# Two-layer trunk of gated FFNs, attention plus state-space mixing, cross-attention

A Trainium2 kernel in Tile, and a series of changes to it. Each change is traced through the code, then its result is given.

The kernel runs two layers, each with a gated FFN, a mixer that joins attention and an eight-group state-space part, cross-attention to a memory, and a second FFN. Weights arrive in the order of `PLAN` through three `raw` buffers and five `wh`/`wl` pairs, and the large products are three F32R matmuls over high and low parts. Background work is written as generators which `tick` advances between foreground matmuls, using modelled engine clocks to choose the order of emission. PSUM banks are handed out by `bank` and returned by `give` once their readers have been emitted. The `t2` tiles have no such guard: they share 28 slots, which Tile assigns at first writes and frees after last uses, reads or writes, and Tile also places the semaphores.

## The inputs

The reference program's inputs, by name, type and shape:

~~~text
x: float32 [1, 256, 1024]
mem: float32 [1, 256, 1024]
norm_g: float32 [2, 8, 1024]
ffn1_gate: float32 [2, 1024, 2816]
ffn1_up: float32 [2, 1024, 2816]
ffn1_down: float32 [2, 2816, 1024]
w_in: float32 [2, 1024, 12832]
b_gate: float32 [2, 2048]
conv_w: float32 [2, 4, 4096]
conv_b: float32 [2, 4096]
dt_bias: float32 [2, 32]
a_log: float32 [2, 32]
d_skip: float32 [2, 32]
ssd_norm_g: float32 [2, 2048]
w_att_out: float32 [2, 512, 1024]
w_ssd_out: float32 [2, 2048, 1024]
w_o: float32 [2, 1024, 1024]
mem_norm_g: float32 [2, 1024]
xa_wq: float32 [2, 1024, 1024]
xa_wk: float32 [2, 1024, 1024]
xa_wv: float32 [2, 1024, 1024]
xa_wo: float32 [2, 1024, 1024]
ffn2_gate: float32 [2, 1024, 2816]
ffn2_up: float32 [2, 1024, 2816]
ffn2_down: float32 [2, 2816, 1024]
~~~

## The kernel

This version passes the check below. Parts that the changes do not touch are left out, as marked.

~~~python
import math
from contextlib import ExitStack
import concourse.bass as bass
import concourse.tile as tile
from concourse import mybir
from concourse._compat import with_exitstack
F32 = mybir.dt.float32
F32R = mybir.dt.float32r
I32 = mybir.dt.int32
AF = mybir.ActivationFunctionType
ALU = mybir.AluOpType
AX = mybir.AxisListType
DEPTH = 2
D = 1024
S = 256
KB = D // 128
FF_UNITS = 2816 // 256
GROUPS = 8
EPS = 1e-6
BIG = 1e30
RAW = 3
NBUF = 5
NT2 = 28
NT1 = 4
SPLIT = 4
FF_TOK = 2
MARGIN = 300
AHEAD = 700
SLACK = 180
LAT_A = 130
LAT_V = 120
LAT_P = 200
LAT_B = 60
URGENT = 14
def ffn_plan(name, l):
    p = [(name + m, l, i) for m in ("_gate", "_up") for i in range(FF_TOK)]
    for j in range(FF_TOK, FF_UNITS):
        p += [(name + "_gate", l, j), (name + "_up", l, j)]
        if j == FF_TOK:
            p += [(name + "_down", l, i) for i in range(FF_TOK - 1)]
        if FF_TOK <= j <= FF_UNITS - SPLIT:
            p.append((name + "_down", l, j - 1))
    return p + [(name + "_down", l, FF_UNITS - SPLIT + i) for i in range(SPLIT)]
def plan():
    p = []
    for l in range(DEPTH):
        p += ffn_plan("ffn1", l)
        p += [("dtv", l, 0), ("dtv", l, 1)] + [("vw", l, i) for i in (0, 1)]
        p += [("q", l, 2 * g) for g in range(3)] + [("k", l, 2 * g) for g in range(3)]
        p += [("v", l, 0), ("vw", l, 2), ("vw", l, 3)]
        p += [("q", l, 2 * g + 1) for g in range(3)] + [("k", l, 2 * g + 1) for g in range(3)]
        p += [("gate0", l, u) for u in range(4)] + [("gate1", l, u) for u in range(2)]
        for g in range(GROUPS):
            p.append(("bc", l, g))
            if g >= 2:
                p.append(("ssd_out", l, g - 2))
            p.append(("xs", l, g))
            if g == 1:
                p += [("att_out", l, 0), ("att_out", l, 1)]
            if g % 2 == 0:
                p += [("z", l, g), ("z", l, g + 1)]
            if g == 3:
                p += [("gate1", l, 2), ("gate1", l, 3)]
        p += [("ssd_out", l, 6)] + [("xa_wk", l, u) for u in range(3)]
        p += [("ssd_out", l, 7), ("xa_wk", l, 3), ("xa_wv", l, 0), ("xa_wv", l, 1)] + [("w_o", l, u) for u in range(4)]
        p += [("xa_wv", l, 2), ("xa_wv", l, 3)] + [("xa_wq", l, u) for u in range(4)]
        p += [("xa_wo", l, u) for u in range(4)]
        p += ffn_plan("ffn2", l)
    return p
PLAN = plan()
WIDE = ("vw", "gate0", "gate1", "z", "xa_wv")
def wide(name, i):
    return name in WIDE or name.endswith(("_gate", "_up")) and i < FF_TOK
@with_exitstack
def tile_trunk(ctx: ExitStack, tc: tile.TileContext, x, mem, gains, hparams, chparams, b_gate, wts, out):
    nc = tc.nc
    pool = lambda name, bufs, **kw: ctx.enter_context(tc.tile_pool(name=name, bufs=bufs, **kw))
    const = pool("const", 1)
    prm = pool("prm", 1)
    wp = pool("wp", 1)
    xtp = pool("xtp", 8)
    gp = pool("gp", 2)
    btp = pool("btp", 2)
    t2p = pool("t2p", NT2)
    t1p = pool("t1p", NT1)
    sm = pool("sm", 2)
    psum = pool("psum", 2, space=bass.MemoryType.PSUM)
# ... lines 88 to 90 left out
    def t2(name, shape=(128, 2, 256), dt=F32):
        return t2p.tile(list(shape), dt, name=name, tag="t2")
    def t1(name, shape=(128, 256), dt=F32):
        return t1p.tile(list(shape), dt, name=name, tag="t1")
    def bt(name, shape, dt=F32):
        return btp.tile(list(shape), dt, name=name, tag=f"bt{shape[1]}")
    def small(name, shape, bufs=2):
        return sm.tile(list(shape), F32, name=name, tag=name, bufs=bufs)
    clk = {"PE": 0.0, "DVE": 0.0, "ACT": 0.0, "POOL": 0.0, "DMA": 0.0, "SP": 0.0}
    avail = {}
    last_read = {}
    bank_use = {}
    patterns = {}
    def cells(ap):
        dims = tuple(tuple(d) for d in ap.ap)
        off = ap.offset % dims[0][0] if dims[0][0] else ap.offset
        key = (off, dims[1:])
        if key not in patterns:
            at = {off}
            for step, n in dims[1:]:
                at = {a + step * i for a in at for i in range(n if step else 1)}
            patterns[key] = frozenset(a // 64 for a in at)
        name = ap.tensor.name
        return [(name, c) for c in patterns[key]]
    size = lambda ap: math.prod(d[1] for d in list(ap.ap)[1:])
    scalars = lambda ins: sum(size(i) == 1 for i in ins[1:])
    in_psum = lambda ap: ap.tensor.name in tag_of
    def pe_cost(op, out, ins, k):
        m, n = size(ins[0]), size(ins[1])
        if op == "transpose":
            return 109
        if ins[0].dtype == F32R:
            return n / 2.4 + 13.4
        if m == 64 or out.ap[0][1] == 64 or list(ins[0].ap)[0][1] == 64:
            return 2 * n / 2.4 + 15
        return 2 * max(112, 2 * n / 2.4 + 3)
    table = ["Exp"]
    TABLES = {AF.Silu: "Silu", AF.Exp: "Exp", AF.Tanh: "Exp", AF.Ln: "Ln"}
    def act_cost(op, out, ins, k):
        f = k["func"]
        t = 0
        if f in TABLES and TABLES[f] != table[0]:
            table[0] = TABLES[f]
            t = 1280
        n = 0.836 * size(out) + (50 if in_psum(ins[0]) else 93)
        return t + n + 93 * ("accum_out" in k) + 93 * scalars(ins)
    def dve_cost(op, out, ins, k):
        per = 6.2 if op == "reciprocal" else 0.52 if op == "tensor_scalar" and not in_psum(ins[0]) else 1.04
        return 70 + per * size(ins[0]) + 60 * scalars(ins)
    def pool_cost(op, out, ins, k):
        if k.get("op") == ALU.pow:
            return 580 * size(out)
        return max(475 + 70 * min(size(out) - 1, 2), 300 + 3.5 * size(out))
    def dma_cost(op, out, ins, k):
        return 4 * 128 * size(out) / 360
    now = lambda: clk["PE"]
    class Engine:
        def __init__(self, name, eng, cost, lat, ahead, slack):
            self.fetch = 1100 if name == "DMA" else 0
            self.name, self.eng, self.cost, self.lat, self.ahead, self.slack = name, eng, cost, lat, ahead, slack
        def io(self, a, k):
            outs = [k["out"]] if "out" in k else [a[0]]
            if "accum_out" in k:
                outs.append(k["accum_out"])
            ins = [v for v in a[0 if "out" in k else 1:] if isinstance(v, bass.AP)]
            ins += [v for n, v in k.items() if n not in ("out", "accum_out") and isinstance(v, bass.AP)]
            return outs, ins
        def at(self, ins):
            t = max((avail.get(c, 0) for ap in ins for c in cells(ap)), default=0)
            return max([t] + [self.bank(ap) for ap in ins])
        def bank(self, ap):
            who, end = bank_use.get(ap.tensor.name, (self.name, 0))
            return 0 if who == self.name else end + LAT_B
        def ok(self, *a, **k):
            outs, ins = self.io(a, k)
            c = now() if self.name == "DMA" else clk[self.name]
            return c <= now() + self.ahead and self.at(ins) <= max(c, now()) + self.slack
        def do(self, what, *a, **k):
            outs, ins = self.io(a, k)
            if self.name == "ACT":
                k2 = dict(k, func=a[2])
            else:
                k2 = k
            start = max(clk[self.name], self.at(ins), self.bank(outs[0]), now() + self.fetch)
            end = start + self.cost(what, outs[0], ins, k2)
            clk[self.name] = end
            for o in outs:
                for c in cells(o):
                    avail[c] = end + self.lat
            for ap in outs + ins:
                if in_psum(ap):
                    bank_use[ap.tensor.name] = (self.name, end)
            for i in ins:
                last_read[i.tensor.name] = max(last_read.get(i.tensor.name, 0), end)
            return getattr(self.eng, what)(*a, **k)
        def __call__(self, what, *a, **k):
            while not self.ok(*a, **k):
                yield
            self.do(what, *a, **k)
    PE = Engine("PE", nc.tensor, pe_cost, LAT_P, 0, -MARGIN)
    ACT = Engine("ACT", nc.scalar, act_cost, LAT_A, AHEAD, SLACK)
    DVE = Engine("DVE", nc.vector, dve_cost, LAT_V, AHEAD, SLACK)
    POOL = Engine("POOL", nc.gpsimd, pool_cost, 60, AHEAD, SLACK)
    DMA = Engine("DMA", nc.sync, dma_cost, 1900, 1e9, 0)
    slots = {"ps": [0.0] * 2, "un": [0.0] * 2, "acc": [0.0] * 4}
    tag_of = {}
    def has(tag, n=1):
        return sum(t <= now() for t in slots[tag]) >= n
    def bank(tag, name, shape):
        assert slots[tag], tag
        slots[tag].remove(min(slots[tag]))
        p = (accp if tag == "acc" else psum).tile(list(shape), F32, name=name, tag=tag)
        tag_of[p.tensor.name] = tag
        return p
    def give(p):
        slots[tag_of[p.tensor.name]].append(last_read[p.tensor.name] + 100)
    def ps(name, shape=(128, 2, 256)):
        return bank("ps", name, shape)
    def un(name, shape=(128, 2, 256)):
        while not has("un"):
            idle()
        return bank("un", name, shape)
    def acc_tile(name):
        return bank("acc", name, (128, 512))
    tasks = []
    def spawn(gen):
        tasks.append(gen)
        return gen
    def tick():
        if 8 * (st["dve"] - 2 * st["got"]) + max(0, 16 - st["pos"]) < URGENT:
            feed()
        for t in list(tasks):
            try:
                next(t)
            except StopIteration:
                tasks.remove(t)
        feed()
    stuck = [0]
    def idle():
        t = now()
        tick()
        if now() == t:
            clk["PE"] += 50
            stuck[0] += 1
            if stuck[0] > 2000:
                raise RuntimeError(f"the schedule is stuck: {[t.__name__ for t in tasks]}")
        else:
            stuck[0] = 0
    def until(t):
        while t in tasks:
            idle()
    h = [const.tile([128, D], F32, name=f"h{t}") for t in range(2)]
    for c in (slice(0, 512), slice(512, 1024)):
        DMA.do("dma_start", h[0][:, c], x[:128, c])
    def gain(ap):
        g = gp.tile([128, D], F32, name="gain")
        DMA.do("dma_start", g, ap.partition_broadcast(128))
        return g
    first_gain = gain(gains[0, 0])
    ii = sm.tile([128, 128], I32, name="ii", bufs=1)
    nc.gpsimd.iota(ii, pattern=[[1, 128]], base=0, channel_multiplier=-1)
    ident = const.tile([128, 128], F32, name="ident")
    nc.vector.tensor_scalar(ident, ii, 0.0, None, op0=ALU.is_equal)
    causal = const.tile([128, 128], F32, name="causal")
    nc.vector.tensor_scalar(causal, ii, 0.0, None, op0=ALU.is_ge)
    after = const.tile([128, 128], F32, name="after")
    nc.vector.tensor_scalar(after, ii, 0.0, None, op0=ALU.is_lt)
    nhalf = const.tile([128, 1], F32, name="nhalf")
# ... lines 259 to 264 left out
    def half(i):
        u, a = divmod(i, 2)
        n = 1152 if PLAN[u][0] == "dtv" else 2048
        return u, a, n, slice(a * n // 2, (a + 1) * n // 2)
    def feed():
# ... lines 270 to 280 left out
        while st["act"] < st["dma"] and st["act"] // 2 < st["freed"] + NBUF:
# ... lines 282 to 284 left out
            if a == 0:
                units[u] = (wp.tile([128, 2048], F32R, name="wh", bufs=NBUF),
                            wp.tile([128, 2048], F32R, name="wl", bufs=NBUF))
# ... lines 288 to 291 left out
        while st["dma"] < total and raw_free and raw_free[0] <= now():
            raw_free.pop(0)
            u, a, n, s = half(st["dma"])
            raw = wp.tile([128, 1024], F32, name="raw", bufs=RAW)[:, :n // 2]
            DMA.do("dma_start", raw, wts[u][:, s])
            raws[st["dma"]] = raw
            st["dma"] += 1
    def get(name, l, i):
        u = st["got"]
        assert PLAN[u] == (name, l, i), (PLAN[u], name, l, i)
        st["got"] += 1
        st["pos"] = 0
        while u not in units:
            assert u < st["freed"] + NBUF, "weights"
            idle()
        wh, wl = units[u]
        k, n = dict(dtv=(4, 1152)).get(name, (2 if name in ROWS else 4 if wide(name, i) else KB, 2048))
        v = lambda w: w[:, :n].rearrange("p (k c) -> p k c", k=k)
        return v(wh), v(wl), u
    def drop(w):
        order_freed.add(w[2])
        while st["freed"] in order_freed:
            order_freed.remove(st["freed"])
            st["freed"] += 1
    def wait(*aps, tag="ps", n=1):
        while not has(tag, n) or PE.at(aps) + MARGIN > now():
            yield
    def split(hi, lo, src):
        yield from ACT("activation", hi, src, AF.Copy)
        yield from DVE("tensor_sub", lo, src, hi.bitcast(F32))
    def mm1(o, a, b, start, stop):
        if not start and o.ap[-1][1] == 512:
            tick()
        while PE.at((a, b)) > now():
            idle()
        PE.do("matmul", o, a, b, start=start, stop=stop)
    def mm3(o, a, b, start, stop):
        tick()
        st["pos"] += 1
        mm1(o, a[0], b[0], start, False)
        mm1(o, a[0], b[1], False, False)
        mm1(o, a[1], b[0], False, stop)
    def mm3t(o, a, b, start, stop):
        yield from PE("matmul", o, a[0], b[0], start=start, stop=False)
        yield from PE("matmul", o, a[0], b[1], start=False, stop=False)
        yield from PE("matmul", o, a[1], b[0], start=False, stop=stop)
    both = lambda p, *ix: (p[0][ix], p[1][ix])
    al = slice(None)
# ... lines 340 to 342 left out
    def xk(xx, k, cols):
        tiles = xx[k // 2]
        return tiles[0][:, k % 2, cols], tiles[1][:, k % 2, cols]
    def wide_pass(o, ws, xx, t):
        for i, w in enumerate(ws):
            tok_major(o, w, xx, t, 4 * i, 4)
    def wide_units(name, l, b, xx, done):
        ws = [get(name, l, 2 * b)]
        for t in range(2):
            p = un(name, (128, 512))
            tok_major(p, ws[0], xx, t, 0, 4)
            if t == 0:
                ws.append(get(name, l, 2 * b + 1))
            else:
                drop(ws[0])
            tok_major(p, ws[1], xx, t, 4, 4)
# ... lines 359 to 361 left out
    def feat_major(o, w, xx):
        for f in range(2):
            for k in range(KB):
                mm3(o[:, f], both(w, al, k, blk(f)), xk(xx, k, al), k == 0, k == KB - 1)
        drop(w)
    def tok_major(o, w, xx, t, k0=0, kn=KB):
        for k in range(k0, k0 + kn):
            mm3(o, xk(xx, k, tok(t)), both(w, al, k - k0, al), k == 0, k == KB - 1)
    def row_mm(acc, w, xx, t, first, last, mid=None):
        for hf in range(2):
            for k in range(2):
                mm3(acc[t][hf], (xx[0][:, k, tok(t)], xx[1][:, k, tok(t)]), both(w, al, k, HV[hf]),
                    first and k == 0, last and k == 1)
            if hf == 0 and mid:
                mid()
    def accs():
        while not has("acc", 4):
            idle()
        return [[acc_tile("acc") for _ in range(2)] for _ in range(2)]
    def split_tiles(name, n=4):
        return [(t2(name + "h", dt=F32R), t2(name + "l", dt=F32R)) for _ in range(n)]
    def x_tiles():
        xx = [tuple(xtp.tile([128, 2, 256], F32R, name="xT" + c, tag="xT") for c in "hl") for _ in range(4)]
        for p in xx:
            for a in p:
                avail.update((c, math.inf) for c in cells(a))
        return xx
    HV = [slice(0, 512), slice(512, 1024)]
    halves = lambda a: lambda hf: a[:, HV[hf]]
    def squares(src, hf, ms):
        junk = t2("junk", (128, 512))
        yield from ACT("activation", junk, src(hf), AF.Square, scale=1.0 / 32, accum_out=ms[:, hf:hf + 1])
    def root(ms):
        r = small("r", [128, 1], 4)
        yield from POOL("tensor_scalar", r, ms[:, 0:1], ms[:, 1:2], EPS, op0=ALU.add, op1=ALU.add)
        yield from POOL("tensor_tensor", r, r, nhalf, op=ALU.pow)
        return r
# ... lines 399 to 413 left out
    def prenorm(xx, src, g, t):
        ms = small("ms", [128, 2], 6)
        for hf in range(2):
            yield from squares(src, hf, ms)
        r = yield from root(ms)
        yield from normed(xx, src, r, g, t)
# ... lines 420 to 462 left out
    def row_units(name, l, n, src, chain):
        acc = accs()
        for i in range(n - SPLIT):
            xx = src(i)
            w = get(name, l, i)
            for t in range(2):
                row_mm(acc, w, xx, t, i == 0, False)
            drop(w)
        m = n - SPLIT
        return row_finish(acc, lambda i: get(name, l, m + i), lambda i: src(m + i), SPLIT, m == 0, chain)
    def ffn(name, l, xx, ready, make_chain, early=lambda: None):
        hts = {}
        def act(j, g, u):
            s = t2("silu")
            yield from ACT("activation", s, g, AF.Silu)
            give(g)
            yield from DVE("tensor_mul", s, s, u)
            give(u)
            yield from split(*hts[j], s)
        def gate_tok(res, p):
            s = t2("hm0", (128, 512))
            yield from ACT("activation", s, p, AF.Silu)
            give(p)
            res.append(s)
# ... lines 487 to 499 left out
        def new_h(j):
            hts[j] = (t2("hth", dt=F32R), t2("htl", dt=F32R))
# ... lines 502 to 520 left out
        def down(j):
            until(pend[0])
            until(pend[j])
            w = get(name + "_down", l, j)
            for t in range(2):
                row_mm(acc, w, hts[j], t, j == 0, False)
            drop(w)
# ... lines 528 to 546 left out
        def hidden(i):
            until(pend[m + i])
            return hts[m + i]
        return row_finish(acc, lambda i: get(name + "_down", l, m + i), hidden, SPLIT, False, chain)
    masks = []
    def make_masks():
        for qt in range(2):
            nk = 128 * (qt + 1)
            m = const.tile([128, 3, nk], F32, name=f"mask{qt}")
            it = t2p.tile([128, nk], I32, name="diff", tag="t2")
# ... lines 557 to 562 left out
            for gi, d in ((1, 4), (2, 16)):
                mod = t2p.tile([128, nk], I32, name="mod", tag="t2")
# ... lines 565 to 568 left out
    def load_params(l):
        chp = prm.tile([128, 192], F32, name="chp", bufs=1)
        DMA.do("dma_start", chp, chparams[l])
        hp = prm.tile([128, 3, 32], F32, name="hp", bufs=1)
        DMA.do("dma_start", hp, hparams[l].partition_broadcast(128))
        return chp, hp
    def mix(l, xx, ready, params, kv):
# ... lines 576 to 583 left out
        acsD = dram.tile([32, 256], F32, name="acsD")
        def decays(dt_raw):
# ... lines 586 to 610 left out
            for t in range(2):
                yield from PE("matmul", pa[:, t * 32:t * 32 + 32], causal, a[:, t], start=True, stop=True)
            yield from PE("matmul", pa[:, 64:96], after, a[:, 0], start=True, stop=True)
            for t in range(2):
                yield from PE("matmul", pa[:32, 128 + t * 128:256 + t * 128], a[:, t], causal, start=True, stop=True)
            yield from DVE("tensor_scalar", nacs.rearrange("p t h -> p (t h)"), pa[:, :64], -1.0, None, op0=ALU.mult)
            yield from ACT("activation", ea.rearrange("p t h -> p (t h)"), pa[:, 32:96], AF.Exp)
            acsT = small("acsT", [32, 256], 1)
            yield from DVE("tensor_copy", acsT, pa[:32, 128:384])
            give(pa)
            yield from DMA("dma_start", acsD, acsT)
            while DMA.at((acsD,)) > now():
                yield
        vt = [None] * 6
        def evac_v(i, t, p, a):
            if vt[i] is None:
                vt[i] = t2("v")
            if t is None:
                yield from ACT("activation", vt[i], p, AF.Copy)
            else:
                yield from ACT("activation", vt[i][:, t], p[:, a:a + 256], AF.Copy)
            give(p)
        dt_raw = small("dt_raw", [128, 2, 32], 1)
        def evac_dt(t, p):
            yield from DVE("tensor_copy", dt_raw[:, t], p[:, :32])
            yield from evac_v(0, t, p, 32)
        def evac_vw(a, t, p):
            for h_ in range(2):
                if vt[a + 2 * h_] is None:
                    vt[a + 2 * h_] = t2("v")
                yield from ACT("activation", vt[a + 2 * h_][:, t], p[:, blk2(h_)], AF.Copy)
            give(p)
        wd = {}
        for t in range(2):
            p = un("dtv", (128, 512))
            for i in range(2):
                if t == 0:
                    wd[i] = get("dtv", l, i)
                tok_major(p[:, :288], wd[i], xx, t, 4 * i, 4)
                if t == 1:
# ... lines 651 to 653 left out
            for i in range(2):
                if t == 0:
                    wd[2 + i] = get("vw", l, i)
                tok_major(p, wd[2 + i], xx, t, 4 * i, 4)
                if t == 1:
# ... lines 659 to 661 left out
        def late_v():
            w = get("v", l, 0)
            p = un("v")
            for t in range(2):
                tok_major(p[:, t], w, xx, t)
            drop(w)
            spawn(evac_v(1, None, p, 0))
            wide_units("vw", l, 1, xx, lambda t, p: spawn(evac_vw(3, t, p)))
        qs, ks = [None] * 6, [None] * 6
        def evac_qk(dst, i, p, scale):
            dst[i] = t2("qk")
            yield from ACT("activation", dst[i], p, AF.Copy, scale=scale)
            give(p)
        def qk(o):
            for name, dst, sc in (("q", qs, -0.125), ("k", ks, 1.0)):
                for g in range(3):
                    p = un(name)
                    feat_major(p, get(name, l, 2 * g + o), xx)
                    last = spawn(evac_qk(dst, 2 * g + o, p, sc))
            return last
        att = [None, None]
        p_free = [4]
        def pair(i, prev):
# ... lines 685 to 689 left out
            for qt in range(2):
                nk = 128 * (qt + 1)
                per = 512 // nk if nk == 256 else 3
                msk = masks[qt].rearrange("p g k -> p (g k)")
                mn = [3e38, 3e38]
                for x in range(2):
                    Ps[x].append(bt("P", (128, 3 * nk)))
                for g0 in range(0, 3, per):
                    gs = range(g0, min(3, g0 + per))
                    yield from wait(*[t[i // 2 + 2 * g] for g in gs for t in (qs, ks)], tag="acc", n=2)
                    scs = [acc_tile("sc") for _ in range(2)]
                    for g in gs:
                        for x in range(2):
                            yield from PE("matmul", scs[x][:, (g - g0) * nk:(g - g0 + 1) * nk],
                                          qs[2 * g + i // 2][hbs[x], i % 2, tok(qt)],
                                          ks[2 * g + i // 2][hbs[x], i % 2, :nk], start=True, stop=True)
                    part = slice(g0 * nk, (g0 + len(gs)) * nk)
                    for x in range(2):
                        low = small("mn", [128, 1], 8)
                        yield from DVE("tensor_tensor_reduce", out=Ps[x][qt][:, part], in0=scs[x][:, :len(gs) * nk],
                                       in1=msk[:, part], scale=1.0, scalar=mn[x], op0=ALU.add, op1=ALU.min,
                                       accum_out=low)
                        mn[x] = low
# ... lines 713 to 729 left out
            for g in range(3):
                yield from wait(*Ps[0], *Ps[1], n=2)
                pps, pTs = [ps("pT", (128, 512)) for _ in range(2)], []
                for x in range(2):
                    P0, P1 = Ps[x]
                    yield from PE("transpose", pps[x][:, 0:128], P0[:, blk(g)], ident)
                    yield from PE("transpose", pps[x][:, 128:256], P1[:, g * 256:g * 256 + 128], ident)
                    yield from PE("transpose", pps[x][:, 256:384], P1[:, g * 256 + 128:g * 256 + 256], ident)
                if g == 2:
                    p_free[0] += 4
                for x in range(2):
                    pT = t2("pT", (128, 384))
                    if g == 1:
                        yield from DVE("tensor_copy", pT, pps[x][:, :384])
                    else:
                        yield from ACT("activation", pT, pps[x][:, :384], AF.Copy)
                    give(pps[x])
# ... lines 747 to 749 left out
                for kt, qq in ((0, slice(0, 256)), (1, slice(128, 256))):
                    for x in range(2):
                        hh = 2 * i + x
                        vs = slice((hh % 4) * 64, (hh % 4) * 64 + 64)
                        yield from PE("matmul", po[hbs[x], qq], vv[:, kt, vs], pTs[x][:, :256] if kt == 0 else pTs[x][:, 256:384],
                                      start=g == 0 and kt == 0, stop=g == 2 and kt == 1)
            yield from split(att[i // 2][0][:, i % 2], att[i // 2][1][:, i % 2], po[:, :256])
            give(po)
        def attention(after_q):
            prev = None
            for i in range(4):
                if i % 2 == 0:
                    while after_q[i // 2] is None or after_q[i // 2] in tasks:
                        yield
                    att[i // 2] = split_tiles("att", 1)[0]
                prev = spawn(pair(i, prev))
            while prev in tasks:
                yield
        after_q = [None, None]
        att_task = spawn(attention(after_q))
        after_q[0] = qk(0)
        late_v()
        after_q[1] = qk(1)
        def gate_bias(which):
            bg = gp.tile([128, D], F32, name="gain")
            DMA.do("dma_start", bg, b_gate[l, which].partition_broadcast(128))
            return bg
        def gate_act(p, bg, b, t, res):
            g = t2("gate", (128, 512))
            yield from DVE("tensor_tensor", g, p, bg[:, HV[b]], op=ALU.add)
            give(p)
            yield from ACT("activation", g, g, AF.Tanh, scale=0.5)
            res[t][b] = g
        def gate_block(which, bg, b, res):
            wide_units(f"gate{which}", l, b, xx, lambda t, p: spawn(gate_act(p, bg, b, t, res)))
        m0, g1 = [[None] * 2, [None] * 2], [[None] * 2, [None] * 2]
        bg = gate_bias(0)
        for b in range(2):
            gate_block(0, bg, b, m0)
        bg = gate_bias(1)
        gate_block(1, bg, 0, g1)
        def conv(p, b0, step, res):
            xr, o = t2("raw_xbc"), t2("conv")
            yield from ACT("activation", xr, p, AF.Copy)
            give(p)
            for f in range(2):
                b = b0 + f * step
                yield from DVE("tensor_scalar", o[:, f], xr[:, f], cw[:, b, 3:4], cb[:, b:b + 1], op0=ALU.mult, op1=ALU.add)
            for k in (2, 1, 0):
                for f in range(2):
                    b = b0 + f * step
                    sh = 3 - k
                    yield from DVE("scalar_tensor_tensor", o[:, f, sh:], xr[:, f, :S - sh], cw[:, b, k:k + 1], o[:, f, sh:],
                                                   op0=ALU.mult, op1=ALU.add)
            yield from ACT("activation", o, o, AF.Silu)
            res.append(o)
        def z_gate(p, res):
            zt = t2("zt")
            yield from ACT("activation", zt, p.rearrange("p (g c) -> p g c", g=2), AF.Silu)
            give(p)
            res.append(zt)
        def decay_block(g, W, cbm, rxs, rz):
            h4 = slice(4 * g, 4 * g + 4)
            while decay_task in tasks:
                yield
            for c in range(2):
                ab = t2("ab", (128, 4, 128))
                yield from DMA("dma_start", ab, acsD[h4, tok(c)].partition_broadcast(128))
                W.append(ab)
            for c in range(2):
                for r in range(4):
                    yield from POOL("tensor_scalar", W[c][:, r], W[c][:, r], nacs[:, c, 4 * g + r:4 * g + r + 1], 0.0,
                                 op0=ALU.add, op1=ALU.min)
            while len(rz) < 2 or not rxs:
                yield
            for c in range(2):
# ... lines 826 to 830 left out
        def ssd(g, rBC, rxs, rz, yy):
# ... lines 832 to 838 left out
            BC = rBC[0]
            yield from wait(BC)
            pc = ps("cb", (128, 512))
            for c in range(2):
                yield from PE("matmul", pc[:, blk(c)], BC[:, 0, tok(c)], BC[:, 1, tok(c)], start=True, stop=True)
            yield from PE("transpose", pc[:, 256:384], BC[:, 0, :128], ident)
            cbm = t1("cbm", (128, 2, 128))
            yield from DVE("tensor_tensor", cbm, pc[:, :256].rearrange("p (c l) -> p c l", c=2),
# ... lines 847 to 856 left out
            for c in range(2):
                for f in range(2):
                    yield from PE("transpose", px[:, c, blk(f)], xs[:, f, tok(c)], ident)
            hv = lambda a: a.rearrange("p a (r d) -> p (a r) d", d=64)
            xdt = t2("xdt")
# ... lines 862 to 872 left out
            po, py = ps("yoff"), ps("y")
            yield from PE("matmul", po[:, 0], bT, xdd, start=True, stop=True)
            stt = t1("st")
            yield from ACT("activation", stt, po[:, 0], AF.Copy)
            for c in range(2):
                for r in range(4):
                    yield from PE("matmul", py[:, c, r * 64:r * 64 + 64], W[c][:, r], xdt[:, c, r * 64:r * 64 + 64],
                                 start=True, stop=True)
            yield from PE("matmul", po[:, 1], BC[:, 1, 128:], stt, start=True, stop=True)
            yield from DVE("tensor_tensor", y, py, y, op=ALU.add)
            give(py)
# ... lines 884 to 896 left out
            yield from POOL("tensor_scalar", ms, ms, EPS, None, op0=ALU.add)
            yield from POOL("tensor_tensor", r, ms, nhalf.to_broadcast([128, 2]), op=ALU.pow)
            for c in range(2):
                yield from ACT("activation", y[:, c], y[:, c], AF.Copy, scale=r[:, c:c + 1])
            yield from wait(y)
            pT = ps("yT")
            for f in range(2):
                for c in range(2):
                    yield from PE("transpose", pT[:, f, tok(c)], y[:, c, blk(f)], ident)
            yh, yl = t2("yh", dt=F32R), t2("yl", dt=F32R)
            for f in range(2):
# ... lines 908 to 913 left out
        def group_units(g):
            if g % 2 == 0:
                rzs.append([])
            rBC, rxs, rz, yy = [], [], rzs[-1], []
            task = spawn(ssd(g, rBC, rxs, rz, yy))
            p = un("BC")
            feat_major(p, get("bc", l, g), xx)
            spawn(conv(p, 16 + g, GROUPS, rBC))
            if g >= 2:
                ssd_out(g - 2)
            p = un("xs")
            feat_major(p, get("xs", l, g), xx)
            spawn(conv(p, 2 * g, 1, rxs))
            if g == 1:
                attend()
            if g % 2 == 0:
                wide_units("z", l, g // 2, xx, lambda t, p: spawn(z_gate(p, rz)))
            return task, yy
        ssd_acc = []
        def ssd_out(g):
            until(groups[g][0])
            if not ssd_acc:
                ssd_acc.extend(accs())
            w = get("ssd_out", l, g)
            for t in range(2):
                row_mm(ssd_acc, w, groups[g][1], t, g == 0, False)
            drop(w)
        def merge0(acc):
            for b in range(2):
                for t in range(2):
                    yield from DVE("scalar_tensor_tensor", m0[t][b], m0[t][b], 1.0, acc[t][b], op0=ALU.add, op1=ALU.mult)
                    give(acc[t][b])
        def attend():
            until(att_task)
            acc = accs()
            for i in range(2):
                w = get("att_out", l, i)
                for t in range(2):
                    row_mm(acc, w, att[i], t, i == 0, i == 1)
                drop(w)
            spawn(merge0(acc))
        groups, rzs = [], []
        for g in range(GROUPS):
            groups.append(group_units(g))
            if g == 3:
                gate_block(1, bg, 1, g1)
            if g == 5:
                kv["norm"]()
        ssd_out(6)
        acc = ssd_acc
        for u in range(3):
            kv["key"](u)
        mm = split_tiles("m")
        def merge(t):
            for b in range(2):
                m = t2("m", (128, 512))
                yield from DVE("scalar_tensor_tensor", m, g1[t][b], 1.0, acc[t][b], op0=ALU.add, op1=ALU.mult)
                give(acc[t][b])
                yield from DVE("tensor_tensor", m, m, m0[t][b], op=ALU.add)
                yield from wait(m)
                p = ps("mT", (128, 2, 2, 128))
                for i in range(4):
                    yield from PE("transpose", p[:, i // 2, i % 2], m[:, blk(i)], ident)
                for i in range(2):
                    hi, lo = mm[2 * b + i]
                    yield from ACT("activation", hi[:, :, tok(t)], p[:, i], AF.Copy, scale=0.5)
                    yield from DVE("scalar_tensor_tensor", lo[:, :, tok(t)], p[:, i], 0.5, hi[:, :, tok(t)].bitcast(F32),
                                                   op0=ALU.mult, op1=ALU.subtract)
                give(p)
        until(groups[7][0])
        w = get("ssd_out", l, 7)
        ms = []
        for t in range(2):
# ... lines 987 to 994 left out
    def xattn(l, xx, K, V):
        qh = []
        def evac_q(p):
            hi, lo = t2("xqh", dt=F32R), t2("xql", dt=F32R)
            yield from ACT("activation", hi, p, AF.Copy, scale=-1.0 / 16)
            yield from DVE("scalar_tensor_tensor", lo, p, -1.0 / 16, hi.bitcast(F32), op0=ALU.mult, op1=ALU.subtract)
            give(p)
            qh.append((hi, lo))
        O = [None] * 4
        def head(hd, ev):
# ... lines 1005 to 1011 left out
            mn = small("xmn", [128, 2], 2)
            yield from DVE("tensor_reduce", out=mn, in_=sc, op=ALU.min, axis=AX.X)
            P = t2("xP")
            den = small("xden", [128, 2], 2)
# ... lines 1016 to 1024 left out
            for mt in range(2):
                for qt in range(2):
                    yield from PE("transpose", pT[:, mt, tok(qt)], P[:, qt, blk(mt)], ident)
            ph, pl = t2("ph", dt=F32R), t2("pl", dt=F32R)
            yield from split(ph, pl, pT)
            give(pT)
            while not has("ps") or None in V[hd // 2]:
                yield
            o = ps("xo")
# ... lines 1034 to 1041 left out
        for hd in range(4):
            p = un("xq")
            feat_major(p, get("xa_wq", l, hd), xx)
            heads.append(spawn(head(hd, spawn(evac_q(p)))))
        return O, heads
    feed()
    raw_free.extend([0.0] * (RAW - 1))
    feed()
    DMA.do("dma_start", h[1], x[128:, :])
    xx = x_tiles()
    ready = [spawn(prenorm(xx, halves(h[t]), first_gain, t)) for t in range(2)]
    for l in range(DEPTH):
        xu = x_tiles()
        par = []
        def early():
            if l == 0:
                spawn(make_masks())
            par.append(load_params(l))
        ready = ffn("ffn1", l, xx, ready, lambda: boundary(gains[l, 1], True, gains[l, 2], xu), early)
        K, V, mx = [], {}, []
        def norm_mem():
            g = gain(gains[l, 8])
            mx.extend(split_tiles("mem"))
            for t in range(2):
                m = [t2("mem", (128, 512)) for _ in range(2)]
                for hf in range(2):
                    DMA.do("dma_start", m[hf], mem[t * 128:(t + 1) * 128, HV[hf]])
                yield from prenorm(mx, lambda hf: m[hf], g, t)
        def start_norm():
            kv["task"] = spawn(norm_mem())
        def evac_kv(dst, p):
            hl = (t2("kvh", dt=F32R), t2("kvl", dt=F32R))
            yield from split(*hl, p)
            give(p)
            dst.append(hl)
        def key(hd):
            until(kv["task"])
            p = un("xk")
            feat_major(p, get("xa_wk", l, hd), mx)
            spawn(evac_kv(K, p))
        def evac_v(b, t, p):
            hl = (t2("kvh", (128, 512), F32R), t2("kvl", (128, 512), F32R))
            yield from split(*hl, p)
            give(p)
            V[b][t] = hl
        def value(b):
            V[b] = [None, None]
            wide_units("xa_wv", l, b, mx, lambda t, p: spawn(evac_v(b, t, p)))
# ... lines 1090 to 1097 left out
        def attended(i):
            until(heads[i])
            return O[i]
        ready = row_units("xa_wo", l, 4, attended, chain)
        xx = x_tiles() if l + 1 < DEPTH else None
        ready = ffn("ffn2", l, xf, ready,
                    lambda: boundary(gains[l, 7], True, gains[l + 1, 0] if xx is not None else None, xx))
    for r in ready:
        until(r)
ROWS = ("ffn1_down", "ffn2_down", "att_out", "ssd_out", "w_o", "xa_wo")
def _pack(inputs):
    import numpy as np
    A = {k: np.asarray(v) for k, v in inputs.items()}
    def cols(w):
        f = w.shape[1]
        return w.reshape(8, 128, f // 256, 256).transpose(2, 1, 0, 3).reshape(f // 256, 128, 2048)
    def wide_cols(w):
        b = w.shape[1] // 512
        return w.reshape(2, 4, 128, b, 512).transpose(3, 0, 2, 1, 4).reshape(2 * b, 128, 2048)
    def rows(w):
        k = w.shape[0]
        return w.reshape(k // 256, 2, 128, 1024).transpose(0, 2, 1, 3).reshape(k // 256, 128, 2048)
    chs, packs = [], {}
    for l in range(DEPTH):
# ... lines 1122 to 1130 left out
        B, C = xbc[:, 2048:3072], xbc[:, 3072:]
        dtv = np.concatenate([dt, v[:, :256]], 1).reshape(2, 4, 128, 288).transpose(0, 2, 1, 3).reshape(2, 128, 1152)
        put("dtv", np.concatenate([dtv, np.zeros((2, 128, 2048 - 1152), dtv.dtype)], 2))
        put("v", cols(v[:, 256:512]))
        part = lambda i: v[:, 256 * i:256 * i + 256]
# ... lines 1136 to 1160 left out
_ORDER = ["x", "mem", "gains", "hparams", "chparams", "b_gate", "wts"]
def kernel(**inputs):
# ... lines 1163 to 1168 left out
    for name in _ORDER:
        a = np.ascontiguousarray(packed[name])
        arrays[f"in_{name}"] = a
        args.append(nc.dram_tensor(f"in_{name}", a.shape, mybir.dt.from_np(a.dtype), kind="ExternalInput").ap())
    args.append(nc.dram_tensor("out_h", (S, D), F32, kind="ExternalOutput").ap())
# ... lines 1174 to 1178 left out
~~~

## The check

Each version is built for the chip and then run in the instruction-level simulator with its race detector on. The run must end, and the outputs must be finite and agree with the reference within bounds. A version can fail by a data race (a PSUM bank conflict among them), a semaphore race, a deadlock, NaN or inf, wrong values, a read of memory that it has not written, or a refusal by the build. The simulator fills memory that was never written with NaN and refuses most reads of bytes that still belong to an earlier tile. Tile gives a tile its slot at its first write; tiles of one tag take their slots in the order in which the code first writes them, while other ready work may be reordered; a deadlock over slots is found when the kernel is built.

## Change 1, to the kernel above

~~~diff
--- before.py
+++ after.py
@@ -957,7 +957,7 @@
             groups.append(group_units(g))
             if g == 3:
                 gate_block(1, bg, 1, g1)
-            if g == 5:
+            if g == 4:
                 kv["norm"]()
         ssd_out(6)
         acc = ssd_acc
~~~

The change starts the memory normalisation, `kv["norm"]()`, after group 4 of the group loop in `mix` instead of after group 5. Two things are to be checked: whether the `gain` slot that `norm_mem` takes from `gp` has no reader still to come, and whether the `t2` tiles of `norm_mem`, held until the key and value units, leave the slots that the later groups need to finish.

`gp` has two slots, and the `gain` tiles that `mix` loads before `norm_mem` are those of `gate_bias(0)` and `gate_bias(1)`. The memory gain takes bias 0's slot. Its four `gate_act` readers call `give(p)` after their add, and with two `un` banks groups 0 to 4 follow them. This place holds.

`NT2 = 28`. During group 5's 120 foreground matmuls `norm_mem` writes eight `mx` tiles and loads its second `mem` pair. Group 5's xs `conv` then first writes `o` beside these ten, eight gates, two `zt`, four `ab` (groups 5 and 6), the B/C `conv`, `xr`, and group 4's `yh` and `yl`. Those are 28; `o` is the 29th.

Gates wait for `merge`, `mx` for `key`, the `mem` pair for a `junk` written after `o`; the tiles of groups 5 and 6 wait for `o`. Only `ssd_out(4)` frees `yh` and `yl`, and group 5's `px` transposes, which need `o`, precede its last matmuls. `tc.manual_schedule()` keeps TensorE's instructions in the order written, so no slot comes free.

Verdict: it deadlocks.

Result: the version deadlocked.

~~~text
DeadlockException: Deadlock detected!
Tile conv_5538 (needed by I-5557, InstTensorScalarPtr from kernel.py::185) is waiting for a slot of tag 't2' of pool 't2p' (bufs=28); all of that tag's slots are held by ab_5280, ab_5282, ab_5543, ab_5545, conv_5364, gate_3379, gate_3480, gate_3556, gate_3647, gate_3690, gate_3726, gate_4878, gate_4949, mem_5527, mem_5528, memh_5260, memh_5262, memh_5264, memh_5266, meml_5261, meml_5263, meml_5265, meml_5267, raw_xbc_5537, yh_5440, yl_5441, zt_5208, zt_5257.
Tile raw_5623 (needed by I-5624, InstDMACopy from kernel.py::185) is waiting for a slot of tag 'raw' (without tag= or offset=, a tile's tag is its name) of pool 'wp' (bufs=3); all of that tag's slots are held by raw_5501, raw_5518, raw_5569.
[cut]
~~~

## Change 2, to the kernel above

This one passes the check and is taken as given; a later change starts from it.

~~~diff
--- before.py
+++ after.py
@@ -27,9 +27,8 @@
 MARGIN = 300
 AHEAD = 700
 SLACK = 180
-LAT_A = 130
+LAT_A = 60
 LAT_V = 120
-LAT_P = 200
 LAT_B = 60
 URGENT = 14
 def ffn_plan(name, l):
@@ -116,14 +115,14 @@
     scalars = lambda ins: sum(size(i) == 1 for i in ins[1:])
     in_psum = lambda ap: ap.tensor.name in tag_of
     def pe_cost(op, out, ins, k):
-        m, n = size(ins[0]), size(ins[1])
         if op == "transpose":
-            return 109
-        if ins[0].dtype == F32R:
-            return n / 2.4 + 13.4
-        if m == 64 or out.ap[0][1] == 64 or list(ins[0].ap)[0][1] == 64:
-            return 2 * n / 2.4 + 15
-        return 2 * max(112, 2 * n / 2.4 + 3)
+            cycles = 256
+        elif ins[0].dtype == F32R:
+            cycles = size(ins[1])
+        else:
+            m = size(ins[0])
+            cycles = 4 * max(m, size(ins[1])) * (m / 128 if m == 64 else 1)
+        return cycles / 2.4 + 2.5
     table = ["Exp"]
     TABLES = {AF.Silu: "Silu", AF.Exp: "Exp", AF.Tanh: "Exp", AF.Ln: "Ln"}
     def act_cost(op, out, ins, k):
@@ -138,9 +137,7 @@
         per = 6.2 if op == "reciprocal" else 0.52 if op == "tensor_scalar" and not in_psum(ins[0]) else 1.04
         return 70 + per * size(ins[0]) + 60 * scalars(ins)
     def pool_cost(op, out, ins, k):
-        if k.get("op") == ALU.pow:
-            return 580 * size(out)
-        return max(475 + 70 * min(size(out) - 1, 2), 300 + 3.5 * size(out))
+        return 300 + (165 if k.get("op") == ALU.pow else 3.5) * size(out)
     def dma_cost(op, out, ins, k):
         return 4 * 128 * size(out) / 360
     now = lambda: clk["PE"]
@@ -187,11 +184,11 @@
             while not self.ok(*a, **k):
                 yield
             self.do(what, *a, **k)
-    PE = Engine("PE", nc.tensor, pe_cost, LAT_P, 0, -MARGIN)
+    PE = Engine("PE", nc.tensor, pe_cost, 100, 0, -MARGIN)
     ACT = Engine("ACT", nc.scalar, act_cost, LAT_A, AHEAD, SLACK)
     DVE = Engine("DVE", nc.vector, dve_cost, LAT_V, AHEAD, SLACK)
     POOL = Engine("POOL", nc.gpsimd, pool_cost, 60, AHEAD, SLACK)
-    DMA = Engine("DMA", nc.sync, dma_cost, 1900, 1e9, 0)
+    DMA = Engine("DMA", nc.sync, dma_cost, 900, 1e9, 0)
     slots = {"ps": [0.0] * 2, "un": [0.0] * 2, "acc": [0.0] * 4}
     tag_of = {}
     def has(tag, n=1):
~~~

## Change 3, on top of change 2

~~~diff
--- before.py
+++ after.py
@@ -954,7 +954,7 @@
             groups.append(group_units(g))
             if g == 3:
                 gate_block(1, bg, 1, g1)
-            if g == 5:
+            if g == 4:
                 kv["norm"]()
         ssd_out(6)
         acc = ssd_acc
~~~

The change calls `kv["norm"]()` after group 4 instead of group 5, with the planning clocks already on the replaced cost formulas. Two things are to be checked: whether the `t2` slots hold the `mem` tiles together with everything groups 5 to 7 first write before those tiles are released, and whether the `gain` tile of `norm_mem` takes a slot whose gate bias `gate_act` has finished reading.

`norm_mem` takes eight `mx` tiles, read by `key` after `ssd_out(6)`, and two `mem` tiles per token tile. Eight gate tiles last until `merge`. When group 5's xs `conv` first writes `o`, `norm_mem` is in its second token tile, so these are 18. Two `zt` shared by groups 4 and 5, two `ab` each for groups 5 and 6, group 5's B/C `conv`, `xr`, and group 4's `yh` and `yl` make 28, all of `NT2`.

Group 5's `zt`, `ab` and B/C tile need its xs, which is `o`; group 6's `ab` need group 6's xs, whose matmuls come after `ssd_out(4)`. The `mem` pair needs a `junk` tile written after `o`. `yh` and `yl` are freed by `ssd_out(4)`, but `px`'s transposes of that xs are emitted before its last matmuls, and `tc.manual_schedule()` keeps TensorE's instructions in the order written. Every release stands behind `o`.

The memory `gain` takes the slot of `gate_bias(0)`, whose four adds precede the later `un` tiles because `give(p)` follows each add. That place holds; the `t2` slots alone close the circle.

Verdict: it deadlocks.

Result: the version deadlocked.

~~~text
DeadlockException: Deadlock detected!
Tile conv_5532 (needed by I-5553, InstTensorScalarPtr from kernel.py::182) is waiting for a slot of tag 't2' of pool 't2p' (bufs=28); all of that tag's slots are held by ab_5275, ab_5277, ab_5539, ab_5541, conv_5362, gate_3380, gate_3508, gate_3557, gate_3652, gate_3688, gate_3726, gate_4881, gate_4947, mem_5515, mem_5516, memh_5256, memh_5258, memh_5260, memh_5262, meml_5257, meml_5259, meml_5261, meml_5263, raw_xbc_5531, yh_5441, yl_5442, zt_5202, zt_5252.
Tile raw_5624 (needed by I-5625, InstDMACopy from kernel.py::182) is waiting for a slot of tag 'raw' (without tag= or offset=, a tile's tag is its name) of pool 'wp' (bufs=3); all of that tag's slots are held by raw_5503, raw_5534, raw_5563.
[cut]
~~~

## Change 4, to the kernel above

~~~diff
--- before.py
+++ after.py
@@ -49,7 +49,7 @@
         p += [("q", l, 2 * g) for g in range(3)] + [("k", l, 2 * g) for g in range(3)]
         p += [("v", l, 0), ("vw", l, 2), ("vw", l, 3)]
         p += [("q", l, 2 * g + 1) for g in range(3)] + [("k", l, 2 * g + 1) for g in range(3)]
-        p += [("gate0", l, u) for u in range(4)] + [("gate1", l, u) for u in range(2)]
+        p += [("gate0", l, u) for u in range(4)]
         for g in range(GROUPS):
             p.append(("bc", l, g))
             if g >= 2:
@@ -59,8 +59,8 @@
                 p += [("att_out", l, 0), ("att_out", l, 1)]
             if g % 2 == 0:
                 p += [("z", l, g), ("z", l, g + 1)]
-            if g == 3:
-                p += [("gate1", l, 2), ("gate1", l, 3)]
+            if g in (1, 3):
+                p += [("gate1", l, g - 1), ("gate1", l, g)]
         p += [("ssd_out", l, 6)] + [("xa_wk", l, u) for u in range(3)]
         p += [("ssd_out", l, 7), ("xa_wk", l, 3), ("xa_wv", l, 0), ("xa_wv", l, 1)] + [("w_o", l, u) for u in range(4)]
         p += [("xa_wv", l, 2), ("xa_wv", l, 3)] + [("xa_wq", l, u) for u in range(4)]
@@ -787,7 +787,6 @@
         for b in range(2):
             gate_block(0, bg, b, m0)
         bg = gate_bias(1)
-        gate_block(1, bg, 0, g1)
         def conv(p, b0, step, res):
             xr, o = t2("raw_xbc"), t2("conv")
             yield from ACT("activation", xr, p, AF.Copy)
@@ -955,9 +954,9 @@
         groups, rzs = [], []
         for g in range(GROUPS):
             groups.append(group_units(g))
-            if g == 3:
-                gate_block(1, bg, 1, g1)
-            if g == 5:
+            if g in (1, 3):
+                gate_block(1, bg, g // 2, g1)
+            if g == 4:
                 kv["norm"]()
         ssd_out(6)
         acc = ssd_acc
~~~

The change moves the first `gate1` block from before the group loop to after group 1, in `plan` and in `mix`, and calls `kv["norm"]()` after group 4 instead of 5. Two things are to be checked: whether the `get` calls for `gate1` meet `PLAN` in the same order, and whether the `t2` slots suffice for the `g1` and `mem` tiles beside those of the groups in flight.

`PLAN` for `g == 1` now reads bc, xs, two `att_out`, then `gate1` 0 and 1; `mix` runs `group_units(1)`, which ends in `attend()`, then `gate_block(1, bg, 0, g1)`, which gets units 0 and 1. For `g == 3`, `g - 1` and `g` are 2 and 3, and `g // 2` is block 1. The assertion in `get` holds.

The move shortens the life of two `g1` tiles, but from group 3 on all eight gates are live until `merge`. After group 4, `norm_mem` adds eight `mx` tiles and two `mem` tiles. At group 5's xs `conv` two `zt`, four `ab`, the B/C `conv`, `xr`, and group 4's `yh` and `yl` bring this to 28, all of `NT2`; `o` needs a 29th.

`mx` waits for `key`, the `mem` pair for a later `junk`, group 5's tiles for `o`, and group 6's `ab` for an xs computed after `ssd_out(4)`. `ssd_out(4)` would free `yh` and `yl`, but its last matmuls follow `px`'s transposes of `o`, and `tc.manual_schedule()` keeps TensorE's instructions in the order written. Nothing is released.

Verdict: it deadlocks.

Result: the version deadlocked.

~~~text
DeadlockException: Deadlock detected!
Tile conv_5538 (needed by I-5557, InstTensorScalarPtr from kernel.py::185) is waiting for a slot of tag 't2' of pool 't2p' (bufs=28); all of that tag's slots are held by ab_5280, ab_5282, ab_5543, ab_5545, conv_5364, gate_3379, gate_3480, gate_3556, gate_3647, gate_4261, gate_4311, gate_4886, gate_4950, mem_5527, mem_5528, memh_5260, memh_5262, memh_5264, memh_5266, meml_5261, meml_5263, meml_5265, meml_5267, raw_xbc_5537, yh_5440, yl_5441, zt_5208, zt_5257.
Tile raw_5623 (needed by I-5624, InstDMACopy from kernel.py::185) is waiting for a slot of tag 'raw' (without tag= or offset=, a tile's tag is its name) of pool 'wp' (bufs=3); all of that tag's slots are held by raw_5501, raw_5518, raw_5569.
[cut]
~~~
